# A change to a kernel

A Trainium2 kernel in raw Bass. Each change is traced through the code before it is run; then its result is given, and at the end why.

## The inputs

From the reference program:

~~~python
D_MODEL = 1024
BATCH = 1
SEQ = 256
DEPTH = 2
GRID_W = 64
CTX_LEN = 256
EPS = 1e-6
D_FF = 2816
LRU_WIDTH = 512
LRU_HEADS = 8
LRU_HEAD_DIM = LRU_WIDTH // LRU_HEADS
CONV_WIDTH = 4
CONV_LEFT = 2
RG_C = 8.0
MLP_GROUPS = 4
MLP_GROUP_DIM = 128
MLP_WIDTH = MLP_GROUPS * MLP_GROUP_DIM
CHUNK = 128
ROWS_PER_CHUNK = CHUNK // GRID_W
MIX_WIDTH = LRU_WIDTH + MLP_WIDTH
IN_PROJ_WIDTH = 2 * LRU_WIDTH + 2 * MLP_WIDTH
N_MOD = 9
kernel_name = "hybrid_rglru_chunkmlp_macaron_dit"
_drawn_inputs = setup_inputs
def setup_inputs(seed: int = 0) -> dict:
    key = jax.random.key(seed)
    ks = jax.random.split(key, 32)
    f32 = jnp.float32
    def nrm(k, shape, s):
        return jax.random.normal(k, shape, f32) * s
    def gain(k, shape):
        return 1.0 + 0.02 * jax.random.normal(k, shape, f32)
    u = jax.random.uniform(ks[20], (DEPTH, 2, LRU_WIDTH), f32, minval=0.9, maxval=0.999)
    a0 = u ** (1.0 / RG_C)
    lru_lambda = jnp.log(a0) - jnp.log1p(-a0)
    return {
        "x": nrm(ks[0], (BATCH, SEQ, D_MODEL), 1.0),
        "c": nrm(ks[1], (BATCH, D_MODEL), 1.0),
        "ctx": nrm(ks[2], (BATCH, CTX_LEN, D_MODEL), 1.0),
        "c_ctx": nrm(ks[3], (D_MODEL,), 1.0),
        "w_ada": nrm(ks[4], (DEPTH, D_MODEL, N_MOD * D_MODEL), 0.5 * D_MODEL ** -0.5),
        "b_ada": nrm(ks[5], (DEPTH, N_MOD * D_MODEL), 0.02),
        "ffn1_norm_g": gain(ks[6], (DEPTH, D_MODEL)),
        "ffn1_w_in": nrm(ks[7], (DEPTH, D_MODEL, 2 * D_FF), D_MODEL ** -0.5),
        "ffn1_w_out": nrm(ks[8], (DEPTH, D_FF, D_MODEL), D_FF ** -0.5),
        "mix_norm_g": gain(ks[9], (DEPTH, D_MODEL)),
        "w_in_mix": nrm(ks[10], (DEPTH, D_MODEL, IN_PROJ_WIDTH), D_MODEL ** -0.5),
        "lru_conv_w": nrm(ks[11], (DEPTH, CONV_WIDTH, LRU_WIDTH), CONV_WIDTH ** -0.5),
        "lru_conv_b": nrm(ks[12], (DEPTH, LRU_WIDTH), 0.02),
        "lru_w_r": nrm(ks[13], (DEPTH, 2, LRU_HEADS, LRU_HEAD_DIM, LRU_HEAD_DIM), LRU_HEAD_DIM ** -0.5),
        "lru_b_r": nrm(ks[14], (DEPTH, 2, LRU_WIDTH), 0.02),
        "lru_w_i": nrm(ks[15], (DEPTH, 2, LRU_HEADS, LRU_HEAD_DIM, LRU_HEAD_DIM), LRU_HEAD_DIM ** -0.5),
        "lru_b_i": nrm(ks[16], (DEPTH, 2, LRU_WIDTH), 0.02),
        "lru_lambda": lru_lambda,
        "sgu_norm_g": gain(ks[17], (DEPTH, MLP_WIDTH)),
        "sgu_w": nrm(ks[18], (DEPTH, MLP_GROUPS, CHUNK, CHUNK), CHUNK ** -0.5),
        "sgu_b": nrm(ks[19], (DEPTH, MLP_GROUPS, CHUNK), 0.02),
        "w_out_mix": nrm(ks[21], (DEPTH, MIX_WIDTH, D_MODEL), MIX_WIDTH ** -0.5),
        "ffn2_norm_g": gain(ks[22], (DEPTH, D_MODEL)),
        "ffn2_w_in": nrm(ks[23], (DEPTH, D_MODEL, 2 * D_FF), D_MODEL ** -0.5),
        "ffn2_w_out": nrm(ks[24], (DEPTH, D_FF, D_MODEL), D_FF ** -0.5),
        "final_norm_g": gain(ks[25], (D_MODEL,)),
    }
def setup_inputs(seed=0):
    import zlib
    import numpy as np
    out = dict(_drawn_inputs(seed))
    spreads = {}
    factors = {'ffn1_norm_g': 8.0,
     'mix_norm_g': 3.915,
     'lru_b_r': 37.353,
     'lru_b_i': 32.555,
     'sgu_norm_g': 8.0,
     'sgu_b': 8.0,
     'ffn2_norm_g': 8.0,
     'final_norm_g': 7.949,
     'lru_conv_b': 3.174}
    for name, (base, spread) in spreads.items():
        noise = np.random.default_rng([zlib.crc32(name.encode()), seed]).standard_normal(out[name].shape)
        drawn = base * np.exp(spread * noise) if base else spread * noise
        out[name] = __import__('jax').numpy.asarray(drawn.astype(out[name].dtype))
    for name, factor in factors.items():
        out[name] = (out[name] * factor).astype(out[name].dtype)
    return out
~~~

## The kernel

This version passes the check below. Parts that the changes do not touch are left out, as marked.

~~~python
from contextlib import ExitStack
import numpy as np
import concourse.bass as bass
from concourse import mybir
F32 = mybir.dt.float32
F32R = mybir.dt.float32r
ACT = mybir.ActivationFunctionType
ALU = mybir.AluOpType
AX_X = mybir.AxisListType.X
P = 128
D = 1024
KD = D // P
SEQ = 256
T = 512
DFF = 2816
KF = DFF // P
DEPTH = 2
LT = 4
NMOD = 9
EPS = 1e-6
RING = 4
# ... lines 22 to 29 left out
             (1, 2), (1, 4), (1, 6), (1, 7), (1, 5), (1, 8)]
assert sorted(ADA_ORDER) == [(l, m) for l in range(DEPTH) for m in range(NMOD)][2:]
RING_MODS = {(0, 0): 5, (0, 1): 5, (1, 0): 5, (1, 1): 0}
GAP_NORMS = (1,)
# ... lines 34 to 40 stand in the diff
C_CVEC = 0
C_BADA = C_CVEC + KD * 2
C_GAIN = C_BADA + DEPTH * NMOD * KD
C_CONV = C_GAIN + (DEPTH * 3 + 1) * KD
C_BR = C_CONV + DEPTH * 5 * LT
C_BI = C_BR + DEPTH * 2 * LT
C_LAM = C_BI + DEPTH * 2 * LT
C_SGU = C_LAM + DEPTH * 2 * LT
N_PAR = C_SGU + DEPTH * LT
def schedule():
    at, slot, mod, ring, ffn, tile = {}, 0, 0, 0, 0, 0
    for l in range(DEPTH):
        for i, part in enumerate(("ffn0", "mix", "ffn1")):
# ... lines 54 to 75 left out
def build(nc, x_t, params, head_w, ada_w, weights, gate_w, sgu_w, sgu_b, out):
    with ExitStack() as ctx:
        def sb(name, shape, dt=F32, scope=ctx):
            return scope.enter_context(nc.sbuf_tensor(name, shape, dt))
        def sem(name):
            return ctx.enter_context(nc.semaphore(name))
        res = sb("res", [P, KD, T])
        with ExitStack() as ada_scope:
            ada_z = sb("ada_z", [P, KD, SLOT], F32, ada_scope)
        z_hi = sb("z_hi", [P, KD, T], F32R)
        z_lo = sb("z_lo", [P, KD, T], F32R)
# ... lines 87 to 93 left out
        scr = sb("scr", [P, 3, T])
# ... lines 95 to 98 left out
        par = sb("par", [P, N_PAR])
        c_cols = sb("c_cols", [P, KD, 32])
        ident = sb("ident", [P, P])
        ones = sb("ones", [P, P])
        lam_t = sb("lam_t", [P, 6, DEPTH * 2 * LT])
        half_b = sb("half_b", [P, 2, DEPTH * 2 * LT])
        tok = sb("tok", [P, 4])
        tokr = sb("tokr", [P, 4])
        mhalf = sb("mhalf", [P, 4])
        bn6 = sb("bn6", [P, 4, 6])
        bn2 = sb("bn2", [P, 4, 2])
        warm = sb("warm", [P, 1])
# ... lines 111 to 117 left out
        with ExitStack() as y_scope:
            y_hi = sb("y_hi", [P, KD, T], F32R, y_scope)
            y_lo = sb("y_lo", [P, KD, T], F32R, y_scope)
        l_s = sb("l_s", [P, 4, T])
        l_q = sb("l_q", [P, 4, T])
        l_bx = sb("l_bx", [P, 4, T])
        l_a = sb("l_a", [P, 4, T])
        y_lru = sb("y_lru", [P, LT, T])
        gl = sb("gl", [P, LT, T])
        v_n = sb("v_n", [P, 4, 512])
        y_sgu = sb("y_sgu", [P, LT, T])
        xpad = sb("xpad", [P, 2, 2, SEQ + 3])
        xc = sb("xc", [P, LT, T])
        bd = sb("bd", [P, 16, P])
        ws = sb("ws", [P, LT, P])
        bs = sb("bs", [P, LT, P])
# ... lines 134 to 140 stand in the diff
        pre_in = [sem(f"pre_in{i}") for i in range(4)]
        acc_done, acc_read, pre_done = sem("acc_done"), sem("acc_read"), sem("pre_done")
# ... lines 143 to 149 stand in the diff
        hid_hi_ready, hid_lo_ready = sem("hid_hi_ready"), sem("hid_lo_ready")
        res_ready, sq_ready, sqsum_ready = sem("res_ready"), sem("sq_ready"), sem("sqsum_ready")
        lat_done, res_lat_ready, sq_lat_ready = sem("lat_done"), sem("res_lat_ready"), sem("sq_lat_ready")
        total_ready = sem("total_ready")
        ss_done, var_ready, rstd_ready = sem("ss_done"), sem("var_ready"), sem("rstd_ready")
        bcast_done = sem("bcast_done")
        zt_ready, z_hi_ready, z_ready = sem("zt_ready"), sem("z_hi_ready"), sem("z_ready")
        copy_ready, xc_ready, gate_mm = sem("copy_ready"), sem("xc_ready"), sem("gate_mm")
        ti_ready, exp_ready = sem("ti_ready"), sem("exp_ready")
        sqrt_ready, scan_ready = sem("sqrt_ready"), sem("scan_ready")
        gelu_ready, vvar_ready, vrstd_ready = sem("gelu_ready"), sem("vvar_ready"), sem("vrstd_ready")
        vn_ready, spatial_mm, zz_ready = sem("vn_ready"), sem("spatial_mm"), sem("zz_ready")
        y_ready, y_hi_ready, y_lo_ready = sem("y_ready"), sem("y_hi_ready"), sem("y_lo_ready")
        lam_ready, bd_zero, pad_zero = sem("lam_ready"), sem("bd_zero"), sem("pad_zero")
        block = ctx.enter_context(nc.Block())
        COLS = (slice(0, SEQ), slice(SEQ, T))
        LATENT, CONTEXT, BOTH = (COLS[0], COLS[0]), (COLS[1], COLS[1]), (slice(0, T), slice(0, T))
# ... lines 167 to 181 left out
        def halves(n):
            return sum(streams(dft(i)) for i in range(n))
# ... lines 184 to 188 left out
        def z_piece(n, k, s):
            return KD * halves(n) + pieces(n).index((k, s)) + 1
# ... lines 191 to 199 left out
        def _(sp):
            def slot_dma(s, r):
                if isinstance(s, int) and s >= SLOTS:
                    return
                if not isinstance(s, int) or s >= RING:
                    sp.wait_ge(lo_ready, s - (RING - 1))
                src = weights[s] if isinstance(s, int) else weights[bass.ds(s, 1)].rearrange("a p n -> p (a n)")
                sp.dma_start(raw[:, r, :], src).then_inc(raw_in[r], 16)
            def piece(mod, p, r):
# ... lines 209 to 211 left out
                sp.dma_start(ada_raw[:, r, :], src).then_inc(ada_in[r], 16)
            def piece_dma(at, i, p):
# ... lines 214 to 222 left out
                for r in range(2):
                    sp.wait_ge(acc_done, ((at["ring"] + i) * KD + p) * 4 + 2 * r + 2)
# ... lines 225 to 232 left out
            def stage(base):
                def body(i):
                    for q in range(4):
                        slot_dma(base + 8 + i * 4 + q, q)
                return body
            def ring_mod(at):
                def body(i):
                    for p in range(KD):
                        piece_dma(at, i, p)
                        slot_dma(at["slot"] + 12 + i * KD + p, p % RING)
                return body
            def run(body, n, peel):
                if n - peel > 0:
                    with sp.Fori(0, n - peel) as i:
                        body(i)
# ... lines 248 to 260 stand in the diff
                piece(0, 0, r)
            for l in range(DEPTH):
                for f in range(2):
                    up, down = AT[l, "up", f], AT[l, "down", f]
# ... lines 265 to 269 left out
                    if final:
                        run(stage(down["slot"]), DOWN_SLOTS // 4, 2)
                        continue
                    body = stage(down["slot"])
                    for i in range(4):
                        body(i)
                        if i == 0:
                            sp.wait_ge(slot_done, down["slot"])
# ... lines 278 to 280 left out
                    if f == 0:
                        sp.wait_ge(slot_done, down["slot"] + DOWN_SLOTS)
                        for a in range(2):
                            sp.dma_start(bd[64 * a:64 * a + 64, :, 64 * a:64 * a + 64], gate_w[l, a]).then_inc(mix_in, 16)
                        sp.dma_start(ws[:], sgu_w[l]).then_inc(mix_in, 16)
                        sp.dma_start(bs[:], sgu_b[l].partition_broadcast(P)).then_inc(mix_in, 16)
                        body = stage(AT[l, "in"]["slot"])
                        run(body, IN_SLOTS // 4, 0)
                        sp.wait_ge(slot_done, AT[l, "out"]["slot"])
# ... lines 290 to 292 left out
            for k in range(0, KD, 2):
                sp.wait_ge(zt_ready, KD * halves(3 * DEPTH) + k + 2)
                sp.dma_start(out[:, k:k + 2, :], res[:, k:k + 2, 0:SEQ]).then_inc(out_done, 16)
            sp.wait_ge(out_done, 16 * KD // 2)
        @block.tensor
        def _(pe):
            def product(bank, blk, r, x_hi, x_lo, k, part, start, stop):
                c = slice(blk * P, (blk + 1) * P)
                to, at = part
                for i, (w, x) in enumerate(((w_hi, x_hi), (w_hi, x_lo), (w_lo, x_hi))):
                    m = pe.matmul(bank[:, to], w[:, r, c], x[:, k, at], start=start and i == 0,
                                  stop=stop and i == 2, skip_group_check=True)
                return m
# ... lines 306 to 329 left out
            def sums(dst, src, s, start, stop):
                for j in range(2):
                    m = 2 * s + j
                    mm = pe.matmul(dst[:, j:j + 1], scr[:, src, m * P:(m + 1) * P], ones[:, 0:1],
                                   start=start and j == 0, stop=stop, skip_group_check=True)
                return mm
            def spread(dst, s):
                for j in range(2):
                    m = 2 * s + j
# ... lines 339 to 368 stand in the diff
            def head_unit(b):
                if b >= 2:
                    pe.wait_ge(head_turned, b - 1)
                pe.wait_ge(head_in[b], 16)
                w = ada_head[:, b, :].rearrange("p (k m j i) -> p k m j i", k=KD, m=2, j=4)
                for k in range(KD):
                    for j in range(4):
                        m = pe.matmul((p_ada, p_misc)[b % 2][32 * j:32 * j + 32, 0:64], c_cols[:, k, :], w[:, k, :, j, :],
                                      start=(k == 0), stop=(k == KD - 1), tile_position=(0, 32 * j))
# ... lines 378 to 393 stand in the diff
                    c = slice(k * P, (k + 1) * P)
                    z = row_cols(n, s)
                    last = k == KD - 1 and s == both
                    if k == 0 and s == 0:
                        pe.wait_ge(lo_ready, base + slots[-1] + 1)
                    pe.wait_ge(z_hi_ready, z_piece(n, k, s))
                    for q in slots:
                        pe.matmul(banks[q][:, COLS[s]], w_hi[:, q, c], z_hi[:, k, z], start=(k == 0 and s == 0),
                                  stop=False, skip_group_check=True)
                        pe.matmul(banks[q][:, COLS[s]], w_lo[:, q, c], z_hi[:, k, z], start=False,
                                  stop=False, skip_group_check=True)
                    pe.wait_ge(z_ready, z_piece(n, k, s))
                    for q in slots:
                        m = pe.matmul(banks[q][:, COLS[s]], w_hi[:, q, c], z_lo[:, k, z], start=False,
                                      stop=last, skip_group_check=True)
                        if last:
                            m.then_inc(slot_done, 1)
# ... lines 411 to 427 left out
            def up_stage(l, f):
# ... lines 429 to 431 left out
                def slot(i, p):
                    q = p % 4
                    j2 = at["ffn"] * KF + i * 2 + p // 2
                    pe.wait_ge(lo_ready, at["slot"] + i * 4 + p + 1)
                    if q % 2 == 0:
                        pe.wait_ge(hid_ready, HID0 - 1 + j2)
# ... lines 438 to 447 stand in the diff
                        for p in range(KD):
                            slot(i * 2 + 1, p)
                            if p % 4 == 3:
# ... lines 451 to 455 left out
            def down_stage(l, f):
# ... lines 457 to 459 left out
                def row(d, dd):
                    for part, n_blk in enumerate((8, 8, 6)):
                        q = 3 * dd + part
                        pe.wait_ge(lo_ready, at["slot"] + 1 + (d - dd) * 3 + q)
# ... lines 464 to 470 left out
                        m.then_inc(slot_done, 1)
                def row_by_stream(d):
                    q = 3 * d
                    pe.wait_ge(lo_ready, at["slot"] + q + 3)
                    pe.wait_ge(res_ready, HID0 - 1 + at["tile"] + d)
                    for s in ss:
                        for k in range(KF):
# ... lines 478 to 481 left out
                            if s == 1 and k in (7, 15, KF - 1):
                                m.then_inc(slot_done, 1)
# ... lines 484 to 499 left out
            def in_stage(l):
# ... lines 501 to 506 left out
                for q in range(SIDE, IN_SLOTS):
                    pe.wait_ge(lo_ready, at["slot"] + q + 1)
# ... lines 509 to 524 left out
                    else:
                        dst = {0: x_bank, 2: (po * 2), 3: pa}[kind][t]
# ... lines 527 to 529 left out
                    m.then_inc(slot_done, 1)
                    if GATE_LAG <= q < GATE_LAG + 8:
# ... lines 532 to 534 left out
                        if u == 0:
                            pe.wait_ge(mix_in, 64 * (l + 1))
# ... lines 537 to 545 left out
                    for g in {12: (0, 1), 13: (2,), 14: (3,)}.get(q, ()):
# ... lines 547 to 550 left out
                        dst = (p_ada, p_misc, po[0], po[1])[g]
# ... lines 552 to 555 left out
            def out_stage(l):
# ... lines 557 to 559 left out
                def slot(d):
                    pe.wait_ge(lo_ready, at["slot"] + 1 + d)
# ... lines 562 to 564 left out
                    m.then_inc(slot_done, 1)
                def rows_by_stream():
                    pe.wait_ge(lo_ready, at["slot"] + KD)
                    for s in ss:
                        for d in split_rows(n):
                            if s == 0:
                                pe.wait_ge(res_ready, HID0 - 1 + at["tile"] + d)
                            for k in range(KD):
                                m = product(tail_bank(d, s, n), k, d % RING, y_hi, y_lo, k, (LATENT, CONTEXT)[s],
                                            k == 0, k == KD - 1)
                                if k == KD - 1:
                                    m.then_inc(slot_done if s else lat_done, 1)
# ... lines 577 to 582 left out
                pe.wait_ge(lo_ready, at["slot"] + 2)
                pe.wait_ge(res_ready, HID0 + at["tile"])
                for k in range(KD):
                    pe.wait_ge(y_lo_ready, KD * l + k + 1)
                    for q in range(2):
                        m = product(po[q], k, q, y_hi, y_lo, k, all_of(len(ss)), k == 0, k == KD - 1)
                        if k == KD - 1:
                            m.then_inc(slot_done, 1)
                for d in range(2, KD - len(split_rows(n))):
                    slot(d)
                if split_rows(n):
                    rows_by_stream()
# ... lines 595 to 603 stand in the diff
                in_stage(l)
                out_stage(l)
                up_stage(l, 1)
                down_stage(l, 1)
        @block.scalar
        def _(act):
            def split_hi(s, r):
                if isinstance(s, int) and s >= SLOTS:
                    return
                if isinstance(s, int):
                    act.wait_ge(raw_in[r], 16 * (s // RING + 1))
                act.activation(w_hi[:, r, :], raw[:, r, :], ACT.Copy).then_inc(hi_ready, 1)
            def hi_in_loop(base, i, per, q):
                r = q % RING
                act.wait_ge(raw_in[r], 16 * ((base + q) // RING + 2) + i * (16 * per // RING))
# ... lines 619 to 622 left out
            def square(d, n):
# ... lines 624 to 627 left out
                dst = head_sq[:, d, :] if n == 0 else scr[:, 2 if d == 0 else d % 2, 0:w]
                act.activation(dst, res[:, d, 0:w], ACT.Square).then_inc(sq_ready, 1)
            def square_half(d, n, s):
# ... lines 631 to 635 left out
                act.activation(scr[:, d % 2, COLS[s]], res[:, d, COLS[s]], ACT.Square).then_inc(
                    sq_ready if s else sq_lat_ready, 1)
            def norm(n, base):
                if n == 3 * DEPTH:
                    return
                def z_high(k, s):
                    act.wait_ge(zt_ready, z_piece(n, k, s))
                    act.activation(z_hi[:, k, row_cols(n, s)], scr[:, k % 3, COLS[s]], ACT.Identity,
                                   bias=n_shift[:, n, k, s:s + 1]).then_inc(z_hi_ready, 1)
# ... lines 645 to 650 stand in the diff
                    split_hi(base + q, q)
                for d in split_rows(n):
                    square_half(d, n, 0)
                if split_rows(n)[0] == 7:
# ... lines 655 to 672 left out
            def up_stage(l, f):
                at = AT[l, "up", f]
                w = dft(3 * l + 2 * f)
                with act.Fori(0, UP_SLOTS // 4) as i:
                    for q in range(4):
                        j = at["ffn"] * KF + i * 2 + q // 2
                        act.wait_ge(slot_done, at["slot"] + 1 + i * 4 + q)
                        if q % 2 == 0:
                            hi_in_loop(at["slot"], i, 4, q)
                            act.activation(scr[:, q // 2, 0:w], pa[q][:, 0:w], ACT.Silu).then_inc(silu_ready, 1)
                        else:
                            hi_in_loop(at["slot"], i, 4, q)
                            act.wait_ge(hid_ready, HID0 + 1 + j)
                            act.activation(h_hi[:, bass.ds(i * 2 + q // 2, 1), all_of(streams(w))[1]].rearrange("p a n -> p (a n)"),
                                           scr[:, 2, 0:w], ACT.Copy).then_inc(hid_hi_ready, 1)
            def down_stage(l, f):
                at = AT[l, "down", f]
                n = 3 * l + 2 * f + 1
                for q in range(DOWN_SLOTS - (3 if split_rows(n) else 0)):
                    act.wait_ge(slot_done, at["slot"] + q + 1)
# ... lines 693 to 698 left out
            def in_stage(l):
# ... lines 700 to 702 left out
                for q in range(IN_SLOTS):
                    act.wait_ge(slot_done, at["slot"] + q + 1)
                    kind, t = q // 4, q % 4
                    if kind == 0:
                        c = C_CONV + l * 5 * LT + t
                        act.activation(xc[:, t, :], x_bank[t][:], ACT.Identity, bias=par[:, c + 4 * LT:c + 4 * LT + 1],
                                       scale=par[:, c + 2 * LT:c + 2 * LT + 1])
# ... lines 710 to 713 left out
                    if kind == 2:
                        act.activation(gl[:, t, 0:wl], po[t % 2][:, 0:wl], ACT.Copy).then_inc(copy_ready, 1)
# ... lines 716 to 718 left out
                    if q == 9:
                        act.wait_ge(vrstd_ready, l + 1)
                        for m_ in range(wl // P):
                            m = act.activation(v_n[:, m_, :], pa[m_][:], ACT.Identity, bias=tok[:, m_:m_ + 1],
                                               scale=tokr[:, m_:m_ + 1])
                        m.then_inc(vn_ready, 1)
                    late = GATE_LAG + (l == DEPTH - 1)
                    for u in [u_ for u_ in range(8) if q == u_ + (GATE_LAG if u_ < 4 else late)]:
# ... lines 727 to 733 left out
                        elif u == 0:
                            act.wait_ge(lam_ready, 3)
                        act.activation(l_q[:, r, :], g_r[:], ACT.Tanh, bias=half_b[:, 0, c:c + 1], scale=0.5).then_inc(act_chain, 1)
                        act.activation(l_bx[:, r, :], g_i[:], ACT.Tanh, bias=half_b[:, 1, c:c + 1], scale=0.5).then_inc(ti_ready, 1)
                        act.wait_ge(act_chain, 2 * (8 * l + u) + 1)
                        act.activation(l_a[:, r, :], l_q[:, r, :], ACT.Exp, bias=lam_t[:, 5, c:c + 1],
                                       scale=lam_t[:, 5, c:c + 1]).then_inc(exp_ready, 1)
                        act.activation(l_s[:, r, :], l_q[:, r, :], ACT.Tanh, bias=lam_t[:, 4, c:c + 1],
                                       scale=lam_t[:, 4, c:c + 1]).then_inc(act_chain, 1)
# ... lines 743 to 752 left out
                    for k in {13: range(4), 14: (4, 5), 15: (6, 7)}.get(q, ()):
# ... lines 754 to 756 left out
            def out_stage(l):
                at = AT[l, "out"]
                n = 3 * l + 2
                for q in range(OUT_SLOTS - len(split_rows(n))):
                    act.wait_ge(slot_done, at["slot"] + q + 1)
                    if q == OUT_SLOTS - 1:
                        square(q, n)
                    split_hi(at["slot"] + q + 4, q % 4)
# ... lines 765 to 781 stand in the diff
                down_stage(l, 0)
                in_stage(l)
                out_stage(l)
                up_stage(l, 1)
                down_stage(l, 1)
        @block.vector
        def _(dve):
# ... lines 789 to 793 left out
            def split_lo(s, r):
                if isinstance(s, int) and s >= SLOTS:
                    return
                dve.wait_ge(hi_ready, s + 1)
                dve.tensor_tensor(w_lo[:, r, :], raw[:, r, :], w_hi[:, r, :].bitcast(F32), ALU.subtract).then_inc(lo_ready, 1)
            def ada_turn(mod):
# ... lines 800 to 802 left out
                dst = mods[:, mod * KD:mod * KD + KD, :] if isinstance(mod, int) else mods[:, bass.ds(mod * KD, KD), :]
                dve.tensor_copy(dst, ada_turned[:, :, 0:2]).then_inc(mods_ready, 1)
# ... lines 805 to 819 left out
            def norm(n, base):
                w = dft(n)
                if n == 0:
                    for d in range(1, KD):
                        dve.wait_ge(sq_ready, d + 1)
                        if d > 1:
# ... lines 826 to 839 stand in the diff
                    dve.wait_ge(sqsum_ready, pool_sums(n))
                    for i, d in enumerate(rows):
                        dve.wait_ge(sq_ready if s else sq_lat_ready, KD * n + d + 1 if s else split_before(n) + i + 1)
                        m = dve.tensor_tensor(scr[:, 2, COLS[s]], scr[:, 2, COLS[s]], scr[:, d % 2, COLS[s]], ALU.add)
                        if d == rows[-1]:
                            m.then_inc(total_ready, 1)
                        else:
                            link(m)
                for i, d in enumerate(split_rows(n)):
                    dve.wait_ge(lat_done, split_before(n) + i + 1)
# ... lines 850 to 857 stand in the diff
                    split_lo(base + 2, 2)
                elif split_rows(n):
                    split_lo(base + 1, 1)
                elif n:
                    split_lo(base + 3, 3)
                if 0 < n < 3 * DEPTH:
                    dve.wait_ge(prepped, 2 * n)
                if n == 3 * DEPTH:
                    dve.wait_ge(bcast_done, halves(n) + 1)
                    for k in range(KD):
                        g = C_GAIN + n * KD + k
                        dve.scalar_tensor_tensor(res[:, k, 0:w], res[:, k, 0:w], par[:, g:g + 1], po[1][:, 0:w],
                                                 ALU.mult, ALU.mult).then_inc(zt_ready, 1)
                    return
# ... lines 872 to 879 stand in the diff
                    dve.wait_ge(z_hi_ready, z_piece(n, k, s))
                    dve.scalar_tensor_tensor(z_lo[:, k, row_cols(n, s)], scr[:, k % 3, COLS[s]], n_shift[:, n, k, s:s + 1],
                                             z_hi[:, k, row_cols(n, s)].bitcast(F32), ALU.add, ALU.subtract).then_inc(z_ready, 1)
                def head_turn(b):
                    dve.wait_ge(head_mm, b + 1)
                    dve.transpose(ada_turned[:, 0:2, :].rearrange("p b r -> p (b r)"),
                                  (p_ada, p_misc)[b % 2][:, 0:64]).then_inc(head_turned, 1)
                    dve.wait_ge(head_turned, b + 1)
                    def bias(m):
                        c = C_BADA + m * KD + b
                        return par[:, c:c + 1].to_broadcast([P, 2])
                    dve.tensor_tensor(n_shift[:, 0, b, :], ada_turned[:, 0, 0:2], bias(0), ALU.add)
                    link(dve.scalar_tensor_tensor(n_gain[:, 0, b, :], ada_turned[:, 1, 0:2], 1.0, bias(1), ALU.add, ALU.add))
                    m = dve.tensor_scalar(n_gain[:, 0, b, :], n_gain[:, 0, b, :], par[:, C_GAIN + b:C_GAIN + b + 1], None,
                                          ALU.mult)
# ... lines 895 to 897 left out
                    else:
                        link(m)
                if n == 0:
                    for k in range(KD):
# ... lines 902 to 909 stand in the diff
                for s in range(streams(w)):
                    scaled(0, s)
                    for k in range(KD):
                        if k + 1 < KD:
                            scaled(k + 1, s)
                        z_low(k, s)
                        if split_rows(n) and s == 0:
                            if k == 1 and split_rows(n) == (7,):
                                split_lo(base + 2, 2)
                            if k == 2:
                                dve.wait_ge(slot_done, base)
# ... lines 921 to 929 left out
            def up_stage(l, f):
                at = AT[l, "up", f]
                w = dft(3 * l + 2 * f)
                def slot(i, p):
                    q = p % 4
                    s = at["slot"] + i * 4 + p
                    dve.wait_ge(slot_done, s + 1)
                    if q % 2 == 1:
# ... lines 938 to 941 left out
                        dve.tensor_tensor(scr[:, 2, 0:w], scr[:, q // 2, 0:w], pa[q][:, 0:w], ALU.mult).then_inc(hid_ready, 1)
# ... lines 943 to 978 left out
            def down_stage(l, f):
                at = AT[l, "down", f]
                n = 3 * l + 2 * f + 1
                for q in range(DOWN_SLOTS - (3 if split_rows(n) else 0)):
                    dve.wait_ge(slot_done, at["slot"] + q + 1)
# ... lines 984 to 1007 left out
            def scans(l, t):
# ... lines 1009 to 1023 left out
                dve.tensor_tensor(y_lru[:, t, 0:wl], l_bx[:, r0, 0:wl], l_bx[:, r0 + 1, 0:wl], ALU.add).then_inc(scan_ready, 1)
            def spatial_gate(l, g, wl):
# ... lines 1026 to 1030 left out
                if g == 0:
                    dve.wait_ge(mix_in, 64 * (l + 1))
                dve.scalar_tensor_tensor(o, src, par[:, c:c + 1], bs[:, g, :].unsqueeze(1).to_broadcast([P, m4, P]),
                                         ALU.mult, ALU.add).then_inc(zz_ready, 1)
            def y_full(l, k, wl):
# ... lines 1036 to 1042 left out
                dve.tensor_tensor(y[:, k % 4, 0:wl], y[:, k % 4, 0:wl], factor, ALU.mult).then_inc(y_ready, 1)
# ... lines 1044 to 1049 left out
            def tail(l, q, s, wl):
                done = AT[l, "in"]["slot"] + q + 1
                if q == 12:
                    if l < DEPTH - 1:
                        dve.wait_ge(slot_done, done)
# ... lines 1055 to 1060 left out
                    if l == DEPTH - 1:
                        dve.wait_ge(slot_done, done)
                        split_lo(s, 0)
                if q == 13:
# ... lines 1065 to 1067 left out
                    dve.wait_ge(slot_done, done)
# ... lines 1069 to 1071 left out
                if q == 14:
# ... lines 1073 to 1077 left out
                    dve.wait_ge(slot_done, done)
# ... lines 1079 to 1082 left out
                if q == 15:
# ... lines 1084 to 1086 left out
                    dve.wait_ge(slot_done, done)
# ... lines 1088 to 1093 left out
            def in_stage(l):
# ... lines 1095 to 1097 left out
                for q in range(IN_SLOTS):
# ... lines 1099 to 1104 left out
                    dve.wait_ge(slot_done, at["slot"] + q + 1)
# ... lines 1106 to 1112 left out
                    if q == 7:
                        for m_ in range(m4):
                            m = dve.bn_stats(bn6[:, m_, :], pa[m_][:])
# ... lines 1116 to 1121 left out
            def out_stage(l):
                at = AT[l, "out"]
                n = 3 * l + 2
                for q in range(OUT_SLOTS - len(split_rows(n))):
                    dve.wait_ge(slot_done, at["slot"] + q + 1)
                    residual_row(n, q)
# ... lines 1128 to 1137 stand in the diff
                link(dve.tensor_tensor(lam_t[:, 1, :], lam_t[:, 1, :], lam_t[:, 2, :], ALU.mult))
                link(dve.tensor_tensor(lam_t[:, 2, :], lam_t[:, 1, :], lam_t[:, 1, :], ALU.mult))
                link(dve.tensor_scalar(lam_t[:, 3, :], lam_t[:, 2, :], 1.0 / 17, None, ALU.mult))
                for c in range(15, 1, -2):
                    link(dve.scalar_tensor_tensor(lam_t[:, 3, :], lam_t[:, 3, :], 1.0 / c, lam_t[:, 2, :], ALU.add, ALU.mult))
                link(dve.scalar_tensor_tensor(lam_t[:, 3, :], lam_t[:, 3, :], 1.0, lam_t[:, 1, :], ALU.add, ALU.mult))
                link(dve.tensor_scalar(lam_t[:, 0, :], lam, -1.0, 0.0, ALU.mult, ALU.max))
                link(dve.scalar_tensor_tensor(lam_t[:, 3, :], lam_t[:, 3, :], 2.0, lam_t[:, 0, :], ALU.mult, ALU.add))
                dve.tensor_scalar(lam_t[:, 4, :], lam_t[:, 3, :], 2.0, None, ALU.mult)
                dve.tensor_scalar(lam_t[:, 5, :], lam_t[:, 3, :], -4.0, None, ALU.mult)
                dve.tensor_scalar(half_b[:, 0, :], par[:, C_BR:C_BR + DEPTH * 2 * LT], 0.5, None, ALU.mult)
                dve.tensor_scalar(half_b[:, 1, :], par[:, C_BI:C_BI + DEPTH * 2 * LT], 0.5, None, ALU.mult).then_inc(lam_ready, 1)
            dve.memset(mhalf[:], -0.5).then_inc(hid_ready, HID0)
            dve.memset(bn2[:], 0.0).then_inc(res_ready, HID0)
# ... lines 1152 to 1159 stand in the diff
                down_stage(l, 0)
                in_stage(l)
                out_stage(l)
                up_stage(l, 1)
                down_stage(l, 1)
        @block.gpsimd
        def _(pool):
# ... lines 1167 to 1174 left out
            def prep_norm(l, i):
# ... lines 1176 to 1183 left out
                pool.tensor_tensor(n_gain[:, n, :, :], n_gain[:, n, :, :],
                                   par[:, g:g + KD].unsqueeze(2).to_broadcast([P, KD, 2]), ALU.mult).then_inc(prepped, 1)
            def prep_gate(l, i):
# ... lines 1187 to 1190 left out
                link(pool.tensor_tensor(gates[:, n, :, :], mods[:, a:a + KD, :], bias_of(l, 3 * i + 2), ALU.add))
                pool.tensor_scalar(gates[:, n, :, :], gates[:, n, :, :], 1.0 if i == 1 else 0.5, None,
                                   ALU.mult).then_inc(prepped, 1)
            def norm(n):
                w = dft(n)
                for d in range(1, 1 + pool_sums(n) - pool_sums(n - 1) if n else 1):
                    pool.wait_ge(sq_ready, KD * n + d + 1)
# ... lines 1198 to 1207 stand in the diff
                    pool.tensor_tensor(tokr[:, m], tok[:, m], mhalf[:, m], ALU.pow).then_inc(rstd_ready, 1)
            def in_stage(l):
                m4 = (SEQ if l == DEPTH - 1 else T) // P
                pool.wait_ge(vvar_ready, l + 1)
                link(pool.tensor_scalar(tok[:, 0:m4], bn2[:, 0:m4, 1], EPS, None, ALU.add))
                link(pool.tensor_tensor(tokr[:, 0:m4], tok[:, 0:m4], mhalf[:, 0:m4], ALU.pow))
                link(pool.tensor_tensor(tok[:, 0:m4], bn2[:, 0:m4, 0], tokr[:, 0:m4], ALU.mult))
                pool.tensor_scalar(tok[:, 0:m4], tok[:, 0:m4], -1.0, None, ALU.mult).then_inc(vrstd_ready, 1)
            def zero_blocks(l):
                pool.wait_ge(slot_done, AT[l, "in"]["slot"])
# ... lines 1218 to 1229 left out
            pool.affine_select(out=ident[:], in_=ident[:], compare_op=ALU.not_equal, fill=1.0, base=0,
                               pattern=[[-1, P]], channel_multiplier=1).then_inc(const_ready, 1)
            pool.wait_ge(par_in, 16)
# ... lines 1233 to 1266 left out
def kernel(**inputs):
# ... lines 1268 to 1270 left out
    x_t = np.concatenate([t["x"][0], t["ctx"][0]], axis=0).T.reshape(KD, P, T).transpose(1, 0, 2)
# ... lines 1272 to 1274 left out
    params = np.concatenate([_columns(a) for a in (
# ... lines 1276 to 1296 left out
~~~

## The check

Each version is built for the chip and then run in the instruction-level simulator with its race detector on. The run must end, and the outputs must be finite and agree with the reference within bounds. A version can fail by a data race, a semaphore race, a deadlock, NaN or inf, wrong values, a read of memory that it has not written, or a refusal by the build. The simulator fills memory that was never written with NaN and refuses most reads of bytes that still belong to an earlier tile.

## Change 1, to the kernel above

~~~diff
--- before.py
+++ after.py
@@ -34,7 +34,8 @@
 GATE_LAG = 3
 SIDE = 3
 SWEEP_LAG = 2
-HEAD_SIDE = 4
+HEAD_LAG = 1
+X_PIECES = 4
 HALF = D // 2
 ADA_RING = 2
 LAT0 = 112
@@ -134,7 +135,10 @@
         bank = [ctx.enter_context(nc.psum_tensor(f"bank{i}", [P, 512], F32)) for i in range(8)]
         pa, po, p_ada, p_misc = bank[0:4], bank[4:6], bank[6], bank[7]
         x_bank = pa[0:3] + po[1:2]
-        ss_bank, spread_bank = (p_misc, po[0]), (po[1], p_misc)
+        def ss_bank(n, s):
+            return ((po[0], pa[3]) if n == 0 else (p_misc, po[0]))[s]
+        def spread_bank(n, s):
+            return ((po[1], pa[3]) if n == 0 else (po[1], p_misc))[s]
         raw_in = [sem(f"raw_in{i}") for i in range(RING)]
         ada_in = [sem(f"ada_in{i}") for i in range(ADA_RING)]
         hi_ready, lo_ready, slot_done = sem("hi_ready"), sem("lo_ready"), sem("slot_done")
@@ -143,7 +147,8 @@
         turned, mods_ready = sem("turned"), sem("mods_ready")
         head_in = [sem(f"head_in{i}") for i in range(KD)]
         head_sum, head_mm, head_turned = sem("head_sum"), sem("head_mm"), sem("head_turned")
-        par_in, x_in, out_done, mix_in = sem("par_in"), sem("x_in"), sem("out_done"), sem("mix_in")
+        x_in = [sem(f"x_in{i}") for i in range(X_PIECES)]
+        par_in, out_done, mix_in = sem("par_in"), sem("out_done"), sem("mix_in")
         const_ready, cvec_ready = sem("const_ready"), sem("cvec_ready")
         prepped, pool_chain, dve_chain, act_chain = sem("prepped"), sem("pool_chain"), sem("dve_chain"), sem("act_chain")
         silu_ready, hid_ready = sem("silu_ready"), sem("hid_ready")
@@ -248,13 +253,15 @@
                 for i in range(n - peel, n):
                     body(i)
             ring_stages = [AT[l, "up", f] for l in range(DEPTH) for f in range(2) if AT[l, "up", f]["mods"]]
-            sp.dma_start(par[:], params).then_inc(par_in, 16)
-            sp.dma_start(res[:], x_t).then_inc(x_in, 16)
+            for i in range(X_PIECES):
+                rows = slice(i * KD // X_PIECES, (i + 1) * KD // X_PIECES)
+                sp.dma_start(res[:, rows, :], x_t[:, rows, :]).then_inc(x_in[i], 16)
+                if i == 1:
+                    sp.dma_start(par[:], params).then_inc(par_in, 16)
             for k in range(KD):
                 sp.dma_start(ada_head[:, k, :], head_w[k]).then_inc(head_in[k], 16)
-                if k == 0:
-                    for s in range(RING):
-                        slot_dma(s, s)
+                for q in {0: (0, 1, 2), 2: (3,)}.get(k, ()):
+                    slot_dma(q, q)
             for s in range(RING, 8):
                 slot_dma(s, s % RING)
             for r in range(ADA_RING):
@@ -339,30 +346,25 @@
                     mm = pe.matmul(dst[:, m * P:(m + 1) * P], tokr[:, m:m + 1].to_broadcast([P, P]), ident[:],
                                    start=True, stop=True)
                 return mm
-            def head_norm():
-                pe.wait_ge(const_ready, 1)
-                pe.wait_ge(head_sum, KD - 1)
-                for m in range(T // P):
-                    mm = pe.matmul(po[0][:, m:m + 1], scr[:, 2, m * P:(m + 1) * P], ones[:, 0:1],
-                                   start=(m == 0), stop=True, skip_group_check=True)
-                mm.then_inc(ss_done, 2)
-                pe.wait_ge(rstd_ready, 2)
-                spread(po[1], 0)
-                spread(po[1], 1).then_inc(bcast_done, 2)
             def norm_sums(n, s):
+                if n == 0:
+                    pe.wait_ge(const_ready, 1)
+                    pe.wait_ge(head_sum, KD - 1)
+                    sums(ss_bank(n, s), 2, s, True, True).then_inc(ss_done, 1)
+                    return
                 if split_rows(n):
                     pe.wait_ge(res_ready, HID0 + KD * n - len(split_rows(n)))
                     pe.wait_ge(total_ready, 2 * (n - 1) + s + 1)
-                    sums(ss_bank[s], 2, s, True, True).then_inc(ss_done, 1)
+                    sums(ss_bank(n, s), 2, s, True, True).then_inc(ss_done, 1)
                     return
                 pe.wait_ge(sqsum_ready, pool_sums(n))
                 pe.wait_ge(res_ready, HID0 + KD * n - 1)
-                sums(ss_bank[s], 2, s, True, False)
+                sums(ss_bank(n, s), 2, s, True, False)
                 pe.wait_ge(sq_ready, KD * (n + 1))
-                sums(ss_bank[s], 1, s, False, True).then_inc(ss_done, 1)
+                sums(ss_bank(n, s), 1, s, False, True).then_inc(ss_done, 1)
             def norm_spread(n, s):
                 pe.wait_ge(rstd_ready, halves(n) + s + 1)
-                spread(spread_bank[s], s).then_inc(bcast_done, 1)
+                spread(spread_bank(n, s), s).then_inc(bcast_done, 1)
             def norm(n):
                 norm_sums(n, 0)
                 norm_spread(n, 0)
@@ -378,16 +380,19 @@
                 m.then_inc(head_mm, 1)
             def first_slots(n, base, banks):
                 if n == 0:
-                    for q in range(len(banks)):
-                        pe.wait_ge(lo_ready, base + q + 1)
-                    for k in range(KD):
-                        if k + 2 < KD:
-                            head_unit(k + 2)
-                        pe.wait_ge(z_ready, z_piece(n, k, 1))
-                        for q, dst in enumerate(banks):
-                            m = product(dst, k, q, z_hi, z_lo, k, BOTH, k == 0, k == KD - 1)
-                            if k == KD - 1:
-                                m.then_inc(slot_done, 1)
+                    for step in range(KD + HEAD_LAG):
+                        if step + 1 < KD:
+                            head_unit(step + 1)
+                        for k, slots in ((step, (0, 1)), (step - HEAD_LAG, (2,))):
+                            if not 0 <= k < KD:
+                                continue
+                            if k == 0:
+                                pe.wait_ge(lo_ready, base + slots[-1] + 1)
+                            pe.wait_ge(z_ready, z_piece(n, k, 1))
+                            for q in slots:
+                                m = product(banks[q], k, q, z_hi, z_lo, k, BOTH, k == 0, k == KD - 1)
+                                if k == KD - 1:
+                                    m.then_inc(slot_done, 1)
                     return
                 both = streams(dft(n)) == 2
                 def row(k, s, slots):
@@ -438,10 +443,9 @@
                     for k in range(KD):
                         m = product(pa[q], k, q, z_hi, z_lo, k, part, k == 0, k == KD - 1)
                     m.then_inc(slot_done, 1)
-                side = HEAD_SIDE if n == 0 else SIDE
                 pe.wait_ge(hid_ready, HID0 + at["ffn"] * KF)
-                first_slots(n, at["slot"], pa[0:side])
-                for p in range(side, 4):
+                first_slots(n, at["slot"], pa[0:SIDE])
+                for p in range(SIDE, 4):
                     slot(0, p)
                 if at["mods"]:
                     with pe.Fori(0, at["mods"]) as i:
@@ -595,9 +599,11 @@
                 else:
                     norm(n)
             pe.wait_ge(cvec_ready, 1)
+            norm_sums(0, 0)
+            norm_sums(0, 1)
             head_unit(0)
-            head_norm()
-            head_unit(1)
+            norm_spread(0, 0)
+            norm_spread(0, 1)
             for l in range(DEPTH):
                 up_stage(l, 0)
                 down_stage(l, 0)
@@ -645,6 +651,13 @@
                 if not split_rows(n):
                     for k, s in pieces(n):
                         z_high(k, s)
+                        if n == 0 and s == 1 and k < RING - 1:
+                            split_hi(k + 1, k + 1)
+                        if n == 0 and s == 1 and k == 4:
+                            act.wait_ge(lam_ready, 1)
+                            act.activation(lam_t[:, 1, :], lam_t[:, 0, :], ACT.Exp, scale=-1.0).then_inc(lam_ready, 1)
+                    if n == 0:
+                        act.activation(warm[:], ones[:, 0:1], ACT.Silu)
                     return
                 def weight(q):
                     act.wait_ge(slot_done, base - 3 + q)
@@ -765,17 +778,16 @@
                     if q < OUT_SLOTS - 1:
                         square(q, n)
                 norm(n, at["slot"] + OUT_SLOTS)
-            act.wait_ge(par_in, 16)
-            act.wait_ge(const_ready, 1)
-            act.wait_ge(lam_ready, 1)
-            act.activation(lam_t[:, 1, :], lam_t[:, 0, :], ACT.Exp, scale=-1.0).then_inc(lam_ready, 1)
-            act.activation(c_cols[:, :, 0:2], par[:, C_CVEC:C_CVEC + 2 * KD].rearrange("p (k s) -> p k s", s=2),
-                           ACT.Silu).then_inc(cvec_ready, 1)
-            act.wait_ge(x_in, 16)
             for d in range(KD):
+                if d * X_PIECES % KD == 0:
+                    act.wait_ge(x_in[d * X_PIECES // KD], 16)
                 square(d, 0)
-            for s in range(RING):
-                split_hi(s, s)
+                if d == 3:
+                    act.wait_ge(par_in, 16)
+                    act.wait_ge(const_ready, 1)
+                    act.activation(c_cols[:, :, 0:2], par[:, C_CVEC:C_CVEC + 2 * KD].rearrange("p (k s) -> p k s", s=2),
+                                   ACT.Silu).then_inc(cvec_ready, 1)
+            split_hi(0, 0)
             norm(0, 0)
             for l in range(DEPTH):
                 up_stage(l, 0)
@@ -826,14 +838,9 @@
                             dve.wait_ge(head_sum, d - 1)
                         dve.tensor_tensor(scr[:, 2, :], head_sq[:, 0, :] if d == 1 else scr[:, 2, :], head_sq[:, d, :],
                                           ALU.add).then_inc(head_sum, 1)
-                    split_lo(0, 0)
-                    dve.wait_ge(ss_done, 2)
-                    dve.tensor_scalar(tok[:, 0:4], po[0][:, 0:4], 1.0 / D, EPS, ALU.mult, ALU.add).then_inc(var_ready, 2)
-                    for s in range(1, 4):
-                        split_lo(s, s)
                 def variance(s):
                     dve.wait_ge(ss_done, halves(n) + s + 1)
-                    dve.tensor_scalar(tok[:, 2 * s:2 * s + 2], ss_bank[s][:, 0:2], 1.0 / D, EPS,
+                    dve.tensor_scalar(tok[:, 2 * s:2 * s + 2], ss_bank(n, s)[:, 0:2], 1.0 / D, EPS,
                                       ALU.mult, ALU.add).then_inc(var_ready, 1)
                 def total(s):
                     rows = split_rows(n)
@@ -850,8 +857,10 @@
                     residual(n, d, 0, res_lat_ready)
                 if split_rows(n):
                     total(0)
-                if n:
-                    variance(0)
+                variance(0)
+                if n == 0:
+                    variance(1)
+                    split_lo(0, 0)
                 if split_rows(n) == (6, 7):
                     dve.wait_ge(slot_done, base - 1)
                     residual(n, 6, 1, res_ready)
@@ -872,8 +881,8 @@
                 def scaled(k, s):
                     if k >= 3:
                         dve.wait_ge(z_ready, z_piece(n, k - 3, s))
-                    bank = spread_bank[s] if n else po[1]
-                    dve.wait_ge(bcast_done, halves(n) + (s + 1 if n else 2))
+                    bank = spread_bank(n, s)
+                    dve.wait_ge(bcast_done, halves(n) + s + 1)
                     dve.scalar_tensor_tensor(scr[:, k % 3, COLS[s]], res[:, k, COLS[s]], n_gain[:, n, k, s:s + 1],
                                              bank[:, COLS[s]], ALU.mult, ALU.mult).then_inc(zt_ready, 1)
                 def z_low(k, s):
@@ -902,8 +911,15 @@
                         head_turn(k)
                         for s in range(2):
                             scaled(k, s)
+                        if k == 0:
+                            split_lo(1, 1)
                         for s in range(2):
                             z_low(k, s)
+                        if k in (0, 2):
+                            split_lo(2 + k // 2, 2 + k // 2)
+                        if k == 2:
+                            lam_abs()
+                    softplus()
                     return
                 if AT["norm", n]["gap"]:
                     dve.wait_ge(pre_done, gaps(n))
@@ -1128,10 +1144,12 @@
                     if q < OUT_SLOTS - 1:
                         split_lo(at["slot"] + q + 4, q % 4)
                 norm(n, at["slot"] + OUT_SLOTS)
-            def softplus():
-                lam = par[:, C_LAM:C_LAM + DEPTH * 2 * LT]
+            lam = par[:, C_LAM:C_LAM + DEPTH * 2 * LT]
+            def lam_abs():
+                dve.wait_ge(par_in, 16)
                 link(dve.tensor_scalar(lam_t[:, 0, :], lam, -1.0, None, ALU.mult))
                 dve.tensor_tensor(lam_t[:, 0, :], lam_t[:, 0, :], lam, ALU.max).then_inc(lam_ready, 1)
+            def softplus():
                 dve.wait_ge(lam_ready, 2)
                 link(dve.tensor_scalar(lam_t[:, 2, :], lam_t[:, 1, :], 2.0, None, ALU.add))
                 link(dve.reciprocal(lam_t[:, 2, :], lam_t[:, 2, :]))
@@ -1152,8 +1170,6 @@
             dve.memset(bn6[:], 0.0).then_inc(hid_lo_ready, HID_LO0)
             dve.memset(ada_acc[:, 0, 0:1], 0.0).then_inc(acc_read, ACC0)
             dve.wait_ge(acc_read, ACC0)
-            dve.wait_ge(par_in, 16)
-            softplus()
             norm(0, 0)
             for l in range(DEPTH):
                 up_stage(l, 0)
@@ -1198,10 +1214,6 @@
                     if d > 1:
                         pool.wait_ge(sqsum_ready, pool_sums(n - 1) + d - 1)
                     pool.tensor_tensor(scr[:, 2, 0:w], scr[:, 2, 0:w], scr[:, d % 2, 0:w], ALU.add).then_inc(sqsum_ready, 1)
-                if n == 0:
-                    pool.wait_ge(var_ready, 2)
-                    pool.tensor_tensor(tokr[:, 0:4], tok[:, 0:4], mhalf[:, 0:4], ALU.pow).then_inc(rstd_ready, 2)
-                    return
                 for s in range(streams(w)):
                     m = slice(2 * s, 2 * s + 2)
                     pool.wait_ge(var_ready, halves(n) + s + 1)
~~~

### Trace

1. Hunks in diff order.
- Constants: `HEAD_SIDE` goes; `HEAD_LAG = 1` and `X_PIECES = 4` arrive.
- `ss_bank` and `spread_bank` become functions. For n = 0 they give po[0]/pa[3] and po[1]/pa[3].
- `x_in` becomes four semaphores.
- Sync queue: `res` loads in four pieces, `par` goes after the second, and slots 0 to 2 follow head piece 0, slot 3 follows head piece 2.
- PE norm: `head_norm` is replaced by `norm_sums`/`norm_spread` with n = 0.
- PE `first_slots` for n = 0: banks pa[0:3], slots (0, 1) at row k, slot 2 one row later.
- PE `up_stage` uses `SIDE` = 3 always. The PE start-up order changes.
- ACT `norm`: `split_hi(k + 1, k + 1)` for k < 3 sits between `z_high` calls, an Exp at k = 4, and a Silu into `warm`.
- ACT start-up: squares by piece, `c_cols` after d = 3, and only `split_hi(0, 0)` ahead of `norm`.
- DVE `norm`: two `variance` calls, `split_lo(0, 0)`, then splits 1 to 3 and `lam_abs` inside the k loop, with `softplus` after it.
- DVE start-up: the `par_in` wait and `softplus()` go.
- Pool: the n = 0 special case goes.

2. Input pieces. Piece i covers rows 2i and 2i+1. ACT waits on `x_in[d * X_PIECES // KD]` at d = 0, 2, 4, 6, which is x_in[0], [1], [2], [3], each for 16. Row 7 uses the wait made at d = 6. DVE reads `res` in `scaled` only after `sq_ready` has reached 8 in the head sums. Every row is covered.

3. Does DVE read `par` before it lands, now that its early wait is gone? `head_turn(0)` reads the `C_BADA` columns, and `par_in` is waited on only in `lam_abs` at k = 2. However, `head_turn` starts with `dve.wait_ge(head_mm, b + 1)`. PE raises `head_mm` after `cvec_ready`, and ACT raises `cvec_ready` after `act.wait_ge(par_in, 16)`. The chain orders the read.

4. PSUM banks at the head. `sums` for s = 0 writes po[0] columns 0:2, and for s = 1 writes pa[3] columns 0:2. `variance(1)` reads pa[3] after `ss_done` 2. `spread` for s = 1 writes pa[3] columns 256:512 after `rstd_ready` 2, which needs `var_ready` 2 from `variance(1)`. DVE has therefore left the bank. `scaled(k, 1)` reads pa[3] until k = 7. The slot 3 product into pa[3] comes after `first_slots`, whose last waits are on `z_ready` for piece (7, 1). No two engines meet in pa[3].

5. Pool for n = 0 now uses the general loop: slices 0:2 and 2:4, waits `var_ready` 1 and 2, and `rstd_ready` 1 and 2. PE `norm_spread` waits for 1 and 2, and `scaled` waits for `bcast_done` 1 and 2. With `halves(0)` = 0 the counts match.

6. scr[:, 2, :] holds the square total until PE has read it. `scaled(2, s)` overwrites it after `bcast_done`, whose matmuls follow both `sums` calls on PE. The Trainium skill's tensor page says matmuls start and complete in program order. In addition, `variance(1)` has waited for `ss_done` 2. The overwrite is safe.

7. Now the weight splits, which ACT and DVE hand to each other. ACT, quoted: `split_hi(0, 0)`, then in `norm`, for each piece, `z_high(k, s)` followed by `if n == 0 and s == 1 and k < RING - 1: split_hi(k + 1, k + 1)`. Each `z_high` begins with `act.wait_ge(zt_ready, z_piece(n, k, s))`. The listing of `pieces` is left out, but PE, ACT and DVE index it alike. DVE increments `zt_ready` in the order (0,0), (0,1), (1,0), (1,1). In that order `z_piece` is 1, 2, 3, 4. ACT therefore runs:
 - `split_hi(0)`: `hi_ready` = 1
 - `z_high(0,0)` waits for `zt_ready` ≥ 1, and `z_high(0,1)` for ≥ 2
 - `split_hi(1)`: `hi_ready` = 2
 - `z_high(1,0)` waits for `zt_ready` ≥ 3, and `z_high(1,1)` for ≥ 4
 - `split_hi(2)`: `hi_ready` = 3

8. DVE on trip k = 0. `split_lo(0, 0)` waits for `hi_ready` ≥ 1, which is met. `head_turn(0)` runs. `scaled(0, 0)` and `scaled(0, 1)` bring `zt_ready` to 2. `split_lo(1, 1)` waits for `hi_ready` ≥ 2, met because ACT reaches `split_hi(1)` with `zt_ready` at 2. Both `z_low(0, s)` wait for `z_hi_ready` up to 2, which is met. Then `if k in (0, 2): split_lo(2 + k // 2, 2 + k // 2)` with k = 0 is `split_lo(2, 2)`, whose first line is `dve.wait_ge(hi_ready, s + 1)`, that is, ≥ 3.

9. Can `hi_ready` reach 3 at this point? The third increment is `split_hi(2, 2)`, which ACT issues after `z_high(1, 1)`. ACT is held earlier, at `z_high(1, 0)`, waiting for `zt_ready` ≥ 3. The third `zt_ready` increment is `scaled(1, 0)`, in DVE's trip k = 1, behind the stalled `split_lo(2, 2)` on the same queue. DVE waits for ACT and ACT waits for DVE.

10. Does another order of `pieces(0)` open the cycle? If it were stream-major, (0, 1) would come after all (k, 0) pieces, and `z_high(2, 0)` would need `zt_ready` ≥ 3 before even `split_hi(1)`. DVE would then stop at `split_lo(1, 1)`. The cycle remains. Could something else raise `hi_ready`? The printed `split_hi` increments it once per slot, `split_lo(s)` counts s + 1 with no seed, and the loops that continue the slots come after `norm` on ACT. Nothing else can move it.

11. Remaining trips. k = 2 would be sound: `split_lo(3, 3)` needs `hi_ready` 4, and `split_hi(3, 3)` follows `z_high(2, 1)`, whose `zt_ready` 6 exists by then. The Exp at k = 4 needs `lam_ready` 1 from `lam_abs` at k = 2, and `softplus` needs 2 after the loop; both would be met. PE would have waited for `lo_ready` 2 for slots (0, 1) and 3 for slot 2. Only the k = 0 placement closes a ring.

12. Weighing. Bank moves, input pieces and removed `par` waits are ordered. The wait for `hi_ready` ≥ 3 in DVE's first trip depends on ACT work that needs DVE's second trip, on every schedule and before any weight product completes. The forecast is a stop with ACT at `zt_ready`, DVE at `hi_ready`, and the other queues stuck behind them.

Verdict before the run: it deadlocks (chance of passing: 3 in 100).

### Result

The version deadlocked.

~~~text
DeadlockException: Deadlock detected!
simulate(): machine quiescent with 41 timeline(s) still parked — deadlock:
  core 0 I-11297: parked on SemWait { wait: SyncWait { sync_type: semaphore, id: 117, ant_name: Some("mods_ready"), wait_mode: sem_ge_imm, wait_value: Some(2), wait_reg: None }, receive_overhead_ns: 35 }
  core 0 I-1648: parked on SemWait { wait: SyncWait { sync_type: semaphore, id: 159, ant_name: Some("z_ready"), wait_mode: sem_ge_imm, wait_value: Some(4), wait_reg: None }, receive_overhead_ns: 29 }
[cut]
~~~

## Trying a fix

Steps 8 and 9 found it. The printed part, cut after two entries, shows `z_ready` ≥ 4: PE's row 1 wait, since DVE stands at `split_lo(2, 2)` with `z_ready` at 2. The `mods_ready` ≥ 2 waiter is likely downstream. The split belongs after `scaled(1, 1)`.

~~~diff
--- before.py
+++ after.py
@@ -916,6 +916,6 @@
                         for s in range(2):
                             z_low(k, s)
-                        if k in (0, 2):
-                            split_lo(2 + k // 2, 2 + k // 2)
+                        if k in (1, 2):
+                            split_lo(k + 1, k + 1)
                         if k == 2:
                             lam_abs()
~~~

At k = 1 `zt_ready` is 4 before `split_lo(2, 2)`, so ACT can pass `z_high(1, 1)` and raise `hi_ready` to 3; k = 2 keeps slot 3. PE issues `head_unit(2)` before it waits for `lo_ready` 3 at slot 2's row 0, so `head_turn(2)` is not held. Each slot is still split once, in order. The remaining risk is a fault past the stop, in left-out lines or in the moved softplus and PSUM banks. Chance of passing: 88 in 100.

The patched version passed the check.

The run confirms that moving `split_lo(2, 2)` to DVE's second trip opens the cycle. It passed in the simulator; the patched version was not run on a chip. The patch cures the fault and keeps the interleaved splits, giving up only slot 2's split in the first trip. Another place to mend is ACT's loop, with `split_hi(2, 2)` issued after `z_high(0, 1)`. Input pieces, bank moves and the moved softplus passed only together, and none was tested alone.

## Why change 1 failed

The deciding rule comes from the code: two in-order queues deadlock when each waits for an increment that stands behind the other's wait. A chip would hang too.

Before the change nothing could close such a ring here. ACT issued all four head `split_hi` calls before `norm(0, 0)`, and DVE did its `split_lo` calls before its k loop, so no split waited on a `scaled` call.

The trace in hindsight. Steps 8 and 9 decided it, with the right wait values.

Step 12 is false in "before any weight product completes": `lo_ready` 2 and `z_ready` 2 are both reached before the stall, so PE can issue the k = 0 products of slots 0 and 1. The parked wait for `z_ready` 4 agrees with that.

The listing of `pieces` is left out. Steps 7 to 9 inferred its interleaved order and step 10 tested the other order; the value 4, likely `z_piece(0, 1, 1)`, supports the interleaved one. The pass of the patched version supports the closures of steps 2 to 6, and step 11's account of k = 2 and `softplus`, in the simulator only.

To carry over. When weight splits are interleaved into a loop that two engines walk in step, compare for each trip the count the consumer waits for with the count the producer can reach from what the consumer has issued before that wait, the earlier part of the same trip included.
